# A change to a kernel

A Trainium2 kernel in Tile. Each change is traced through the code before it is run; then its result is given, and at the end why.

## The inputs

From the reference program:

~~~python
D_MODEL = 1024
BATCH = 1
SEQ = 256
DEPTH = 1
N_META = 16
BLOCK = 128
PAD_FRONT = BLOCK - N_META
N_HEADS = 8
QK_NOPE = 64
QK_ROPE = 32
V_DIM = 64
Q_LORA = 256
KV_LORA = 128
ROPE_THETA = 10000.0
ATTN_SCALE = (QK_NOPE + QK_ROPE) ** -0.5
ATTN_WIDTH = N_HEADS * V_DIM
CONV_DIM = 512
CONV_GROUPS = 8
CONV_W = 3
MIX_WIDTH = ATTN_WIDTH + CONV_DIM
IN_COLS = Q_LORA + KV_LORA + QK_ROPE + 3 * CONV_DIM
SPLITS = [Q_LORA, Q_LORA + KV_LORA, Q_LORA + KV_LORA + QK_ROPE,
          Q_LORA + KV_LORA + QK_ROPE + CONV_DIM, Q_LORA + KV_LORA + QK_ROPE + 2 * CONV_DIM]
N_GROUPS = 4
EXPERTS_PER_GROUP = 8
N_EXPERTS = N_GROUPS * EXPERTS_PER_GROUP
TOP_K = 2
D_FF = 256
EPS = 1e-6
NEG_INF = -1e30
CHUNK = 64
Q_BLOCK = 128
DA_HEADS = 4
DA_HEAD_DIM = 64
DA_V_DIM = 2 * DA_HEAD_DIM
DA_WIDTH = DA_HEADS * DA_V_DIM
ALIBI_MAX = 8.0
RET_HEADS = 4
RET_QK_DIM = 64
RET_V_DIM = 128
RET_WIDTH = RET_HEADS * RET_V_DIM
MIX_WIDTH_2 = DA_WIDTH + RET_WIDTH
DA_V_COLS = DA_WIDTH
def setup_inputs(seed=0):
    out = dict(first_inputs(seed))
    for name, value in second_inputs(seed + 1).items():
        if name != "x":
            out[name + "_2"] = value
    return out
def setup_inputs(seed=0):
    import zlib
    import numpy as np
    out = dict(_drawn_inputs(seed))
    spreads = {}
    factors = {'b_group_router': 3.972,
     'attn_norm_g_2': 2.908,
     'da_lambda_q2_2': 7.501,
     'da_lambda_k2_2': 5.629,
     'da_subln_g_2': 7.81,
     'ffn_norm_g_2': 3.974,
     'router_group_b_2': 8.0,
     'router_expert_b_2': 8.0,
     'final_norm_g_2': 8.045,
     'da_lambda_q1_2': 8.0}
    for name, (base, spread) in spreads.items():
        noise = np.random.default_rng([zlib.crc32(name.encode()), seed]).standard_normal(out[name].shape)
        drawn = base * np.exp(spread * noise) if base else spread * noise
        out[name] = __import__('jax').numpy.asarray(drawn.astype(out[name].dtype))
    for name, factor in factors.items():
        out[name] = (out[name] * factor).astype(out[name].dtype)
    return out
~~~

## The kernel

This version passes the check below. Parts that the changes do not touch are left out, as marked.

~~~python
import collections
import math
from contextlib import ExitStack
import numpy as np
import concourse.bass as bass
import concourse.tile as tile
from concourse import mybir
from concourse._compat import with_exitstack
F32 = mybir.dt.float32
F32R = mybir.dt.float32r
BF = mybir.dt.bfloat16
I32 = mybir.dt.int32
U32 = mybir.dt.uint32
AF = mybir.ActivationFunctionType
OP = mybir.AluOpType
AX = mybir.AxisListType
PSUM = bass.MemoryType.PSUM
D = 1024
T = 256
NM = 16
TA = T + NM
EPS = 1e-6
NEG = -1e30
NSLOT = 24
CH = 2048
ZA = 416
C = 64
def _consts():
    p = np.arange(128)
    c = {}
    c["ident"] = np.eye(128)
    c["iota"] = np.broadcast_to(np.arange(256), (128, 256))
    c["pslot"] = p[:, None] + 128.0 * np.arange(16)[None, :]
    c["goff"] = np.broadcast_to(256.0 * np.arange(8), (128, 8))
    c["eoff"] = np.broadcast_to(float(C) * np.arange(32), (128, 32))
    c["gid"] = np.broadcast_to(np.arange(32) // 8, (128, 32))
    c["before"] = (p[:, None] < p[None, :]).astype(float)
    tri = np.where(p[None, :] <= p[:, None], 0.0, NEG)
    c["mask"] = np.concatenate([np.zeros((128, 144)), tri], 1)
    c["freq"] = np.broadcast_to(
        (np.float32(1.0) / np.power(np.float32(10000.0), np.arange(0, 32, 2, dtype=np.float32) / np.float32(32))),
        (128, 16))
    c["mpos"] = (p - 16.0)[:, None]
    dist = np.abs(p[:, None] - p[None, :]).astype(float)
    dist = np.where(p[None, :] // 64 <= p[:, None] // 64, dist, 1e32)
    c["dist"] = np.concatenate([128.0 + p[:, None] - p[None, :], dist], 1)
    c["heads"] = (p[:, None] // 16 == np.arange(512)[None, :] // 64).astype(float)
    rel = np.arange(256)[None, :] - p[:, None]
    for h in range(4):
        g = math.log1p(-2.0 ** (-5.0 - h))
        c[f"dec{h}"] = np.where(rel >= 0, np.exp(g * np.maximum(rel, 0)), 0.0)
    return {k: np.ascontiguousarray(v, np.float32) for k, v in c.items()}
CONST_GROUPS = [["ident", "iota", "pslot", "goff", "eoff", "gid"], ["mask", "freq", "mpos", "before"],
                ["dist", "dec0", "dec1", "dec2", "dec3"], ["heads"]]
SMALL = [("qn", 2), ("kvn", 1), ("aon", 4), ("con", 4), ("cw", 12), ("pmn", 8), ("sub", 1),
         ("gn1", 8), ("an2", 8), ("gn2", 8), ("br1", 40), ("br2", 40)]
def _offsets(items):
    off, r = 0, {}
    for n, w in items:
        r[n] = (off, w)
        off += w
    return r, off
def layout(i):
# ... lines 64 to 77 left out
    o["wukv"] = ukv
    o["wo"] = kt(g("w_out")).reshape(128, 4, CH).transpose(1, 0, 2)
    o["sgu"] = np.concatenate([kt(g("w_sh_gate")), kt(g("w_sh_up"))], 2).reshape(128, 2, CH).transpose(1, 0, 2)
    o["sd"] = kt(g("w_sh_down")).reshape(128, 2048)
    def experts(wg, wu, wd, fw):
        kc = CH // (4 * fw)
        gu = np.concatenate([wg, wu], 2)
        gu = gu.reshape(16, 2, 8 // kc, kc, 128, 2 * fw).transpose(0, 2, 4, 3, 1, 5).reshape(16, 8 // kc, 128, CH)
        dn = wd.reshape(16, 2, fw // 256, 2, 128, 2, 512).transpose(0, 5, 2, 4, 3, 1, 6)
        return gu, dn.reshape(16, fw // 128, 128, CH)
    o["gu1"], o["dn1"] = experts(g("w_gate"), g("w_up"), g("w_down"), 256)
    o["gu2"], o["dn2"] = experts(g("expert_w_gate_2"), g("expert_w_up_2"), g("expert_w_down_2"), 512)
    w = kt(g("w_in_2"))
    nat = lambda a: w[:, :, a:a + 512].reshape(128, 2, CH).transpose(1, 0, 2)
    tr = lambda a: w[:, :, a:a + 512].reshape(128, 8, 2, 2, 128).transpose(2, 0, 3, 1, 4).reshape(2, 128, CH)
    o["wi2"] = np.stack([nat(2560), tr(0), tr(512), nat(1024), tr(1536), nat(2048)])
    o["wo2"] = kt(g("w_out_2")).reshape(128, 4, CH).transpose(1, 0, 2)
    o["wr"] = np.stack([np.concatenate([kt(g(a)), np.zeros((128, 8, 4), np.float32), kt(g(b))], 2).reshape(128, 320)
                        for a, b in (("w_group_router", "w_expert_router"),
                                     ("router_group_w_2", "router_expert_w_2"))])
    o["rows"] = np.stack([g("post_mix_norm"), g("pre_ffn_norm"), g("post_ffn_norm"), g("ffn_norm_g_2"),
                          f["final_norm_g_2"]])
    col = lambda v, n: v.reshape(n, 128).T
    row = lambda v: np.broadcast_to(v.reshape(1, -1), (128, v.size))
    pad = np.full((128, 4), NEG, np.float32)
    sm = {
        "qn": col(g("q_norm"), 2), "kvn": col(g("kv_norm"), 1), "aon": col(g("attn_out_norm"), 4),
        "con": col(g("conv_out_norm"), 4), "cw": g("conv_w").reshape(3, 4, 128).transpose(2, 1, 0).reshape(128, 12),
        "pmn": col(g("pre_mix_norm"), 8), "sub": col(g("da_subln_g_2"), 1),
        "gn1": col(g("pre_ffn_norm"), 8), "an2": col(g("attn_norm_g_2"), 8), "gn2": col(g("ffn_norm_g_2"), 8),
        "br1": np.concatenate([row(g("b_group_router")), pad, row(g("b_expert_router"))], 1),
        "br2": np.concatenate([row(g("router_group_b_2")), pad, row(g("router_expert_b_2"))], 1),
    }
    o["lam"] = np.concatenate([row(g(f"da_lambda_{n}_2")) for n in ("q1", "k1", "q2", "k2")], 1)
    o["small"] = np.concatenate([sm[n] for n, _ in SMALL], 1)
    cs = _consts()
    for n, grp in enumerate(CONST_GROUPS):
        o[f"c{n}"] = np.concatenate([cs[k] for k in grp], 1)
    return {k: np.ascontiguousarray(v) for k, v in o.items()}
class Builder:
    def __init__(self, ctx, tc, a, out):
        self.ctx, self.tc, self.nc, self.a, self.out = ctx, tc, tc.nc, a, out
        self.P = ctx.enter_context(tc.tile_pool(name="keep", bufs=1))
        self.S = ctx.enter_context(tc.tile_pool(name="slots", bufs=1))
        self.empty = collections.deque(range(NSLOT))
        self.held = {}
        self.T = ctx.enter_context(tc.tile_pool(name="temps", bufs=2))
        self.ps = ctx.enter_context(tc.tile_pool(name="banks", bufs=8, space=PSUM))
        cs = {k: v.shape[1] for k, v in _consts().items()}
        self.coff = [_offsets([(k, cs[k]) for k in grp]) for grp in CONST_GROUPS]
        self.soff, self.sn = _offsets(SMALL)
    def slot(self, shape, name, dt=F32):
        i = self.empty.popleft()
        t = self.S.tile(shape, dt, name=name, tag=f"s{i}")
        self.held[id(t)] = (i, t)
        return t
    def free(self, *tiles):
        for t in tiles:
            self.empty.append(self.held.pop(id(t))[0])
    def bank(self):
        return self.ps.tile([128, 512], F32, name="bank")
    def tmp(self, shape, name, dt=F32, bufs=1):
        return self.T.tile(shape, dt, name=name, bufs=bufs)
    def chunk(self, ap):
        t = self.slot([128, CH], "chunk")
        n = ap.shape[-1]
        self.nc.sync.dma_start(t[:, :n], ap)
        return t
    def const(self, t, n, eng):
        offs, w = self.coff[n]
        eng.dma_start(t[:, :w], self.a[f"c{n}"])
        return {k: t[:, o:o + w] for k, (o, w) in offs.items()}
    def rows(self, first, n):
        t = self.slot([128, n, D], "rows")
        r = self.a["rows"]
        self.nc.sync.dma_start(t, bass.AP(tensor=r.tensor, offset=r.offset + first * D, ap=[[0, 128], [D, n], [1, D]]))
        return t
    def rsqrt(self, v, n):
        r = self.tmp([128, 8], "rs", bufs=4)[:, :n]
        self.nc.gpsimd.tensor_tensor(r, v, self.mhalf[:, :n], op=OP.pow)
        return r
    def rms(self, ss, n, width):
        v = self.tmp([128, 8], "ms", bufs=3)
        self.nc.vector.tensor_scalar(v[:, :n], ss, 1.0 / width, EPS, op0=OP.mult, op1=OP.add)
        return self.rsqrt(v[:, :n], n)
    def sumsq(self, eng, out, x, j):
        if eng == "act":
            self.nc.scalar.activation(j, x, AF.Square, accum_out=out)
        else:
            self.nc.vector.scalar_tensor_tensor(j, x, 1.0, x, op0=OP.mult, op1=OP.mult, accum_out=out)
    def evac(self, n, out, in_, scale=None):
        if n % 2:
            if scale is None:
                self.nc.vector.tensor_copy(out, in_)
            else:
                self.nc.vector.tensor_scalar(out, in_, scale, None, op0=OP.mult)
        else:
            self.nc.scalar.activation(out, in_, AF.Copy, scale=1.0 if scale is None else scale)
    def setup(self):
        nc, P, a = self.nc, self.P, self.a
        self.h = P.tile([128, 2, D], F32, name="h")
# ... lines 179 to 182 left out
        self.k = self.const(P.tile([128, self.coff[0][1]], F32, name="const0"), 0, nc.scalar)
        self.small = P.tile([128, self.sn], F32, name="small")
        nc.scalar.dma_start(self.small, a["small"])
        self.pos = P.tile([128, 2], I32, name="pos")
        nc.scalar.dma_start(self.pos, a["pos"])
        self.s = {k: self.small[:, o:o + w] for k, (o, w) in self.soff.items()}
        self.bef = P.tile([128, 128], BF, name="bef")
        self.onesb = P.tile([128, 128], BF, name="onesb")
        self.ones = P.tile([128, 2], F32, name="ones")
        self.ehalf = P.tile([128, 32], BF, name="ehalf")
        self.GS = P.tile([128, 1024], F32R, name="GS")
        self.mhalf = P.tile([128, 8], F32, name="mhalf")
        nc.gpsimd.memset(self.mhalf, -0.5)
    def late_setup(self, before):
        nc = self.nc
        nc.gpsimd.tensor_copy(self.bef, before)
        nc.gpsimd.tensor_scalar(self.ehalf, self.k["eoff"], 1.0 / 128, None, op0=OP.mult)
        nc.gpsimd.memset(self.onesb, 1.0)
        nc.gpsimd.memset(self.ones, 1.0)
    def squares(self, ss, x, t, junk, halves=(0, 1)):
        for e in halves:
            sl = slice(e * 512, e * 512 + 512)
            self.sumsq("act", ss[:, t, e:e + 1], x[:, t, sl], junk[:, sl])
    def root(self, r, ss, t):
        V = self.nc.vector
        V.tensor_scalar(ss[:, t, 2:3], ss[:, t, 0:1], 1.0 / D, EPS, op0=OP.mult, op1=OP.add)
        V.scalar_tensor_tensor(ss[:, t, 3:4], ss[:, t, 1:2], 1.0 / D, ss[:, t, 2:3], op0=OP.mult, op1=OP.add)
        self.nc.gpsimd.tensor_tensor(r[:, t:t + 1], ss[:, t, 3:4], self.mhalf[:, 0:1], op=OP.pow)
    def norms(self):
        return self.tmp([128, 2, 4], "nss", bufs=3), self.tmp([128, 2], "nr", bufs=3)
    def spread(self, p, r, n=128):
        self.nc.tensor.transpose(p, r.to_broadcast([n, 128]), self.k["ident"][:n, :n])
    def mixer1(self):
        nc, a, s = self.nc, self.a, self.s
        V, A, PE = nc.vector, nc.scalar, nc.tensor
# ... lines 218 to 221 left out
        def sub(shape):
            n = int(np.prod(shape[1:]))
            v = gen[:shape[0], off[0]:off[0] + n]
            off[0] += n
            if len(shape) == 2:
                return v
            names = "abcd"[:len(shape) - 1]
            return v.rearrange(f"p ({' '.join(names)}) -> p {' '.join(names)}",
                               **{c: d for c, d in zip(names[1:], shape[2:])})
        self.late_setup(k1["before"])
        xT = [self.slot([128, 4, TA], "xT"), self.slot([128, 4, TA], "xT")]
# ... lines 233 to 239 left out
        xs = self.slot([128, 2, D], "xs")
        ss = sub([128, 4])
# ... lines 242 to 292 left out
        V.tensor_scalar(posf, posf, 16.0, None, op0=OP.add)
# ... lines 294 to 299 left out
        V.tensor_scalar(nn, nn, big, None, op0=OP.add)
# ... lines 301 to 314 left out
        def rope(dst, src, cosb, sinb, n):
            u = ru[:, :32 * n].rearrange("p (a b c) -> p a b c", b=2, c=16)
            v = rv[:, :32 * n].rearrange("p (a b c) -> p a b c", b=2, c=16)
            V.tensor_tensor(u, src, cosb, op=OP.mult)
            V.tensor_tensor(v, src, sinb, op=OP.mult)
            V.tensor_tensor(dst[:, :, 0], u[:, :, 0], v[:, :, 1], op=OP.subtract)
            V.tensor_tensor(dst[:, :, 1], u[:, :, 1], v[:, :, 0], op=OP.add)
# ... lines 322 to 325 left out
        def conv(i, done):
            for j in range(2):
                ck = self.chunk(a["wc"][2 * i + j])
                w = ck.rearrange("p (m k c) -> p m k c", m=2, k=8)
                for m in range(2):
                    p = bank()
                    for k in range(8):
                        PE.matmul(p[:, :258], w[:, m, k], x_(k, NM - 2, TA), start=k == 0, stop=k == 7)
                    done(2 * j + m, p[:, :258])
                self.free(ck)
# ... lines 336 to 405 left out
        scale = float(np.float32((64 + 32) ** -0.5))
        P0 = self.slot([128, 8, 144], "P0")
        P1 = [self.slot([128, 4, TA], "P1"), self.slot([128, 4, TA], "P1")]
        P = lambda t, j: P0[:, j] if t == 0 else P1[j // 4][:, j % 4]
# ... lines 410 to 431 left out
        mT = self.slot([128, 8, T], "mT")
        cw = s["cw"]
        y = mT[:, 4:8]
        def conv_done(m, p):
            V.tensor_scalar(y[:, m], u[:, m, 0:T], cw[:, 3 * m:3 * m + 1], None, op0=OP.mult)
            for j in (1, 2):
                V.scalar_tensor_tensor(y[:, m], u[:, m, j:j + T], cw[:, 3 * m + j:3 * m + j + 1], y[:, m],
                                       op0=OP.mult, op1=OP.add)
            V.tensor_tensor(y[:, m], p[:, 2:258], y[:, m], op=OP.mult)
            A.activation(u[:, m, 0:T], y[:, m], AF.Square)
            A.activation(y[:, m], y[:, m], AF.Copy, scale=s["con"][:, m:m + 1])
            t, e = divmod(m, 2)
            V.reciprocal(sm[:, t, 4 * e:4 * e + 4], sm[:, t, 4 * e:4 * e + 4])
            for j in range(4 * e, 4 * e + 4):
                V.tensor_scalar(P(t, j), P(t, j), sm[:, t, j:j + 1], None, op0=OP.mult)
        conv(2, conv_done)
        self.free(*xT)
        mix = self.slot([128, 2, D], "mix")
        tot = sub([128, T])
        ra = []
        def feat_tot(sq):
            V.tensor_reduce(tot, sq.rearrange("p k t -> p t k"), axis=AX.X, op=OP.add)
        def feat_rstd(r=None):
            p = bank()
            for t in range(2):
                PE.matmul(p[:, t:t + 1], tot[:, t * 128:t * 128 + 128], self.ones[:, 0:1], start=True, stop=True)
            if r is None:
                return self.rms(p[:, 0:2], 2, 512)
            q = sub([128, 2])
            V.tensor_tensor(q, r, r, op=OP.mult)
            V.tensor_tensor(q, p[:, 0:2], q, op=OP.mult)
            f = self.rms(q, 2, 512)
            V.tensor_tensor(f, f, r, op=OP.mult)
            return f
        def w_out(t, c, cks):
            pc = [bank(), bank()]
            for e in range(2):
                for k in range(4):
                    PE.matmul(pc[e], mT[:, 4 * c + k, t * 128:t * 128 + 128],
                              cks[k // 2][:, (k % 2) * D + e * 512:(k % 2) * D + e * 512 + 512],
                              start=k == 0, stop=k == 3)
                if c == 0 and t == 0 and e == 0:
                    ra.append(feat_rstd())
            return pc
        pT = self.slot([128, 2, 8, 128], "pT")
        sqa = self.slot([128, 4, T], "sqa")
        def turn_p(t):
            for e in range(2):
                hs = range(4 * e, 4 * e + 4)
                for kb in range(t + 1):
                    p = bank()
                    for j in hs:
                        PE.transpose(p[:, (j % 4) * 128:(j % 4) * 128 + 128],
                                     P(t, j)[:, NM + kb * 128:NM + kb * 128 + 128], id_)
                    self.evac(kb, pT[:, kb, 4 * e:4 * e + 4], p.rearrange("p (a b) -> p a b", b=128))
                src = P0[:, 4 * e:4 * e + 4, 0:NM] if t == 0 else P1[e][:, :, 0:NM]
                A.activation(pm[t][0][:, 64 * e:64 * e + 64].rearrange("p (h m) -> p h m", m=NM), src, AF.Copy)
            p = bank()
            PE.transpose(p[:, 0:128], pm[t][0], id_)
            self.evac(1, pm[t][1], p[:, 0:128])
        def attend(t):
            po = bank()
            for i in range(4):
                PE.matmul(po[:, i * 128:i * 128 + 128], vm[:, i * 128:i * 128 + 128], pm[t][1], start=True, stop=False)
                for e in range(2):
                    j = 2 * i + e
                    o = po[e * 64:e * 64 + 64, i * 128:i * 128 + 128]
                    for kb in range(t + 1):
                        PE.matmul(o, v[:, kb, j * 64:j * 64 + 64], pT[:, kb, j], start=False, stop=kb == t)
            pv = po.rearrange("p (m q) -> p m q", q=128)
            V.tensor_tensor(mT[:, 0:4, t * 128:t * 128 + 128], pv, s["aon"][:, :, None].to_broadcast([128, 4, 128]),
                            op=OP.mult)
            A.activation(sqa[:, :, t * 128:t * 128 + 128], pv, AF.Square)
        feat_tot(u[:, :, 0:T])
        turn_p(0)
        rc = feat_rstd(rx[:, 0:2])
        self.free(u)
        woc = [self.chunk(a["wo"][j]) for j in (2, 3)]
        def conv_out(t):
            for e, p in enumerate(w_out(t, 1, woc)):
                A.activation(mix[:, t, e * 512:e * 512 + 512], p, AF.Copy, scale=rc[:, t:t + 1])
        conv_out(0)
        attend(0)
        turn_p(1)
        self.free(P0, *P1)
        conv_out(1)
        self.free(*woc)
        attend(1)
        feat_tot(sqa)
        self.free(pT, v, cT)
        g1 = self.rows(0, 2)
        woa = [self.chunk(a["wo"][j]) for j in (0, 1)]
        pa = [w_out(t, 0, woa) for t in range(2)]
        self.free(*woa, gen, mT)
        moe = MoE(self, 1, g1[:, 1])
        ss, r = self.norms()
        def mixed(t):
            for e in range(2):
                me = mix[:, t, e * 512:e * 512 + 512]
                V.scalar_tensor_tensor(me, pa[t][e], ra[0][:, t:t + 1], me, op0=OP.mult, op1=OP.add)
            self.squares(ss, mix, t, moe.xg[:, t])
            self.root(r, ss, t)
            for e in range(2):
                sl = slice(e * 512, e * 512 + 512)
                V.tensor_tensor(mix[:, t, sl], mix[:, t, sl], g1[:, 0, sl], op=OP.mult)
            for e in range(2):
                sl = slice(e * 512, e * 512 + 512)
                V.scalar_tensor_tensor(h[:, t, sl], mix[:, t, sl], r[:, t:t + 1], h[:, t, sl], op0=OP.mult, op1=OP.add)
        mixed(0)
        moe.turn(0)
        moe.squares(0)
        mixed(1)
        moe.root(0)
        moe.logits(0)
        moe.shared_in(0)
        moe.pick(0)
        moe.turn(1)
        moe.squares(1)
        moe.root(1)
        moe.logits(1)
        moe.place(0)
        moe.shared_in(1)
        moe.pick(1)
        moe.split(0)
        moe.shared_act(0)
        moe.split(1)
        moe.shared_act(1)
        moe.shared_out(0)
        moe.place(1)
        moe.rest(1)
        moe.shared_out(1)
        self.free(mix, sqa, g1, moe.xg, moe.xT)
        return moe
    def between(self, moe):
        ss, r = self.norms()
        made = {}
        def after(e):
            if e == 0:
                made["rows"], made["xs"], made["junk"] = self.rows(2, 1), self.slot([128, 2, D], "xs"), self.slot(
                    [128, 2, D], "junk")
            sl = slice(e * 512, e * 512 + 512)
            for t in range(2):
                self.squares(ss, moe.acc, t, made["junk"][:, t], (e,))
                self.nc.vector.tensor_tensor(made["xs"][:, t, sl], moe.acc[:, t, sl], made["rows"][:, 0, sl], op=OP.mult)
        self.link = moe.acc, made, ss, r
        return after
    def mixer2(self):
        nc, a, s = self.nc, self.a, self.s
        V, A, PE = nc.vector, nc.scalar, nc.tensor
        id_, h, bank = self.k["ident"], self.h, self.bank
        acc, made, ss, r = self.link
        rows, xs, junk = made["rows"], made["xs"], made["junk"]
        xT = self.slot([128, 8, T], "xT")
        ss2, r2 = self.norms()
        for t in range(2):
            self.root(r, ss, t)
        for t in range(2):
            for e in range(2):
                sl = slice(e * 512, e * 512 + 512)
                V.scalar_tensor_tensor(h[:, t, sl], xs[:, t, sl], r[:, t:t + 1], h[:, t, sl], op0=OP.mult, op1=OP.add)
                p = bank()
                for k in range(4):
                    PE.transpose(p[:, k * 128:k * 128 + 128], h[:, t, e * 512 + k * 128:e * 512 + k * 128 + 128], id_)
                for k in range(4):
                    A.activation(xT[:, 4 * e + k, t * 128:t * 128 + 128], p[:, k * 128:k * 128 + 128], AF.Copy,
                                 scale=s["an2"][:, 4 * e + k:4 * e + k + 1])
        for t in range(2):
            self.squares(ss2, h, t, junk[:, t])
            self.root(r2, ss2, t)
        self.free(acc, rows, xs, junk)
        misc = self.slot([128, 2048], "misc2")
        qz = self.slot([128, 4, 2, T], "qz")
        qrz = self.slot([128, 2, 2, T], "qrz")
        for z in (qz, qrz):
            nc.gpsimd.memset(z[64:128, :, 0], 0.0)
            nc.gpsimd.memset(z[0:64, :, 1], 0.0)
        lam = self.tmp([128, 8], "lam")
        lj = misc[:, 0:64]
# ... lines 610 to 617 left out
        def nat(i, out, f):
            p = [bank(), bank()]
            w = [self.chunk(a["wi2"][i, j]) for j in range(2)]
            for t in range(2):
                for k in range(8):
                    PE.matmul(p[t], xT[:, k, t * 128:t * 128 + 128], w[k // 4][:, k % 4 * 512:k % 4 * 512 + 512],
                              start=k == 0, stop=k == 7)
                A.activation(out[:, t], p[t], f, scale=r2[:, t:t + 1])
            self.free(*w)
        def tra(i, done):
            for j in range(2):
                ck = self.chunk(a["wi2"][i, j])
                w = ck.rearrange("p (m k c) -> p m k c", m=2, k=8)
                for m in range(2):
                    p = bank()
                    for k in range(8):
                        PE.matmul(p[:, :T], w[:, m, k], xT[:, k], start=k == 0, stop=k == 7)
                    done(2 * j + m, p[:, :T])
                self.free(ck)
# ... lines 637 to 645 left out
        def put_q(m, p):
            for e in range(2):
                hf = slice(64 * e, 64 * e + 64)
                V.scalar_tensor_tensor(qz[hf, m, e], p[hf], 0.125, rb[hf], op0=OP.mult, op1=OP.mult)
# ... lines 650 to 654 left out
        P = [self.slot([128, 4, 2, 128], "P0"), self.slot([128, 2, 2, 256], "P1"), self.slot([128, 2, 2, 256], "P1")]
# ... lines 656 to 684 left out
        def put_r(m, p):
            if m < 2:
                for e in range(2):
                    hf = slice(64 * e, 64 * e + 64)
                    V.tensor_tensor(qrz[hf, m, e], p[hf], rb[hf], op=OP.mult)
            else:
                V.scalar_tensor_tensor(krT[:, m - 2], p, 0.125, rb, op0=OP.mult, op1=OP.mult)
        tra(4, put_r)
# ... lines 693 to 706 left out
        vr = self.slot([128, 2, 512], "vr")
        nat(5, vr, AF.Copy)
        self.free(xT)
        aT = [self.slot([128, 1, 4, 128], "aT0"), self.slot([128, 2, 4, 128], "aT1")]
        o = [self.slot([128, 2, 512], "o"), self.slot([128, 2, 512], "o")]
        mT = self.slot([128, 8, T], "mT")
        ssh = misc[:, 96:112].rearrange("p (c t j) -> p c t j", c=2, t=2)
        po = {}
        heads = lambda x: x.rearrange("p (j e) -> p j e", e=128)
        def normed(c, t):
            oc = o[c][:, t]
            A.activation(oc, po[c, t], AF.Square)
            V.tensor_reduce(ssh[:, c, t], heads(oc), axis=AX.X, op=OP.add)
            r = self.rms(ssh[:, c, t], 4, 128)
            V.tensor_tensor(heads(oc), heads(po[c, t]), r[:, :, None].to_broadcast([128, 4, 128]), op=OP.mult)
            if c:
                V.tensor_tensor(oc, oc, gs[:, t], op=OP.mult)
        def turned(c, t):
            p = bank()
            for j in range(4):
                PE.transpose(p[:, j * 128:j * 128 + 128], o[c][:, t, j * 128:j * 128 + 128], id_)
            A.activation(mT[:, 4 * c:4 * c + 4, t * 128:t * 128 + 128], p.rearrange("p (j q) -> p j q", q=128), AF.Copy,
                         scale=1.0 if c else lam[:, 5:6])
        for t in range(2):
            po[1, t] = bank()
            for j in range(4):
                sl = slice(j * 128, j * 128 + 128)
                PE.matmul(po[1, t][:, sl], s0[:, j, t * 128:t * 128 + 128], vr[:, 0, sl], start=True, stop=t == 0)
                if t:
                    PE.matmul(po[1, t][:, sl], s1[:, j], vr[:, 1, sl], start=False, stop=True)
            normed(1, t)
        for t in range(2):
            for kb in range(t + 1):
                p = bank()
                for j in range(4):
                    PE.transpose(p[:, j * 128:j * 128 + 128], pt(t, j)[:, 0, kb * 128:kb * 128 + 128], id_)
                A.activation(aT[t][:, kb], p.rearrange("p (j q) -> p j q", q=128), AF.Copy)
            po[0, t] = bank()
            for j in range(4):
                sl = slice(j * 128, j * 128 + 128)
                for kb in range(t + 1):
                    PE.matmul(po[0, t][:, sl], aT[t][:, kb, j], v[:, kb, sl], start=kb == 0, stop=kb == t)
            normed(0, t)
        self.free(*P, *aT, v, vr, s0, s1, gs, misc)
        rows = self.rows(3, 1)
        moe = MoE(self, 2, rows[:, 0])
        wo = {c: [self.chunk(a["wo2"][2 * c + j]) for j in range(2)] for c in (1, 0)}
        pw = {}
        def w_out(t, c, halves=(0, 1)):
            for e in halves:
                if c == 1:
                    pw[t, e] = bank()
                for k in range(4):
                    PE.matmul(pw[t, e], mT[:, 4 * c + k, t * 128:t * 128 + 128],
                              wo[c][k // 2][:, (k % 2) * D + e * 512:(k % 2) * D + e * 512 + 512],
                              start=c == 1 and k == 0, stop=c == 0 and k == 3)
        def added(t, e):
            he = h[:, t, e * 512:e * 512 + 512]
            V.tensor_tensor(he, he, pw[t, e], op=OP.add)
            moe.squares(t, (e,))
        turned(1, 0)
        turned(1, 1)
        w_out(0, 1)
        turned(0, 0)
        w_out(0, 0)
        turned(0, 1)
        added(0, 0)
        added(0, 1)
        w_out(1, 1)
        moe.turn(0)
        moe.root(0)
        w_out(1, 0, (0,))
        moe.logits(0)
        w_out(1, 0, (1,))
        self.free(*wo[1], *wo[0])
        moe.split(0)
        moe.pick(0)
        added(1, 0)
        added(1, 1)
        moe.turn(1)
        moe.root(1)
        moe.place(0)
        moe.logits(1)
        moe.split(1)
        moe.pick(1)
        moe.place(1)
        moe.rest(1)
        self.free(mT, rows, *o, moe.xg, moe.xT)
        return moe
    def ending(self):
        ss, r = self.norms()
        made = {}
        def after(e):
            if e == 0:
                made["rows"], made["out"] = self.rows(4, 1), self.slot([128, 2, D], "out")
            for t in range(2):
                self.squares(ss, self.h, t, made["out"][:, t], (e,))
        self.link = made, ss, r
        return after
    def final(self):
        nc, V = self.nc, self.nc.vector
        h = self.h
        made, ss, r = self.link
        grow, o = made["rows"][:, 0], made["out"]
        for t in range(2):
            self.root(r, ss, t)
        for t in range(2):
            for e in range(2):
                sl = slice(e * 512, e * 512 + 512)
                V.scalar_tensor_tensor(o[:, t, sl], h[:, t, sl], r[:, t:t + 1], grow[:, sl], op0=OP.mult, op1=OP.mult)
                (nc.sync, nc.scalar)[e].dma_start(self.out[t * 128:t * 128 + 128, sl], o[:, t, sl])
class MoE:
    def __init__(self, b, n, grow):
        self.b, self.n, self.grow = b, n, grow
        self.FW = 256 if n == 1 else 512
        self.FC = self.FW // 128
        self.xg = b.slot([128, 2, D], "xg")
        self.xhi = b.slot([128, 2, D], "xhi", F32R)
        self.xlo = b.slot([128, 2, D], "xlo", F32R)
        self.xT = b.slot([128, 8, T], "xT")
        misc = b.slot([128, 2048], "misc")
        self.misc = misc
        self.Rc, self.Wc, self.E = (misc[:, i * 512:i * 512 + 512] for i in range(3))
        self.off = 1536
        self.hids = b.slot([128, 4, 512], "hids")
        self.acc = b.slot([128, 2, D], "acc") if n == 1 else b.h
        self.wr = self.Wc[:, 0:320].rearrange("p (k c) -> p k c", c=40)
        b.nc.sync.dma_start(self.Wc[:, 0:320], b.a["wr"][n - 1])
        self.pl = b.bank()
        self.pr = b.bank()
        self.ss, self.r = b.norms()
        self.lg = self.part(2, 40)
        self.mk = self.part(32)
        self.el = self.part(32)
        self.M = self.part(2, 2, 32)
        self.ov = self.part(32)
        self.rank = self.part(2, 32)
        self.g8 = self.part(2, 8)
        self.top = self.part(2, 8)
        self.gi = self.part(8).bitcast(U32)
        self.idx = self.part(2, 8).bitcast(U32)
        self.Mb = self.part(2, 16).bitcast(BF)
        self.slot = self.part(2, 2)
        self.sgs = self.part(8, 2, 2)
        self.G = b.GS[:, 0:512].rearrange("p (t s) -> p t s", t=2)
        self.pg = {}
    def part(self, *shape):
        n = int(np.prod(shape))
        v = self.misc[:, self.off:self.off + n]
        self.off += n
        if len(shape) == 1:
            return v
        names = "abc"[:len(shape)]
        return v.rearrange(f"p ({' '.join(names)}) -> p {' '.join(names)}", **dict(zip(names[1:], shape[1:])))
    def squares(self, t, halves=(0, 1)):
        self.b.squares(self.ss, self.b.h, t, self.xhi[:, t], halves)
    def root(self, t):
        self.b.root(self.r, self.ss, t)
    def turn(self, t, halves=(0, 1)):
        b = self.b
        g = b.s[f"gn{self.n}"]
        for j in halves:
            p = b.bank()
            for k in range(4):
                b.nc.tensor.transpose(p[:, k * 128:k * 128 + 128],
                                      b.h[:, t, (4 * j + k) * 128:(4 * j + k) * 128 + 128], b.k["ident"])
            b.nc.vector.tensor_tensor(self.xT[:, 4 * j:4 * j + 4, t * 128:t * 128 + 128],
                                      p.rearrange("p (k t) -> p k t", t=128),
                                      g[:, 4 * j:4 * j + 4, None].to_broadcast([128, 4, 128]), op=OP.mult)
    def logits(self, t):
        b = self.b
        p = self.pl[:, t * 40:t * 40 + 40]
        for k in range(8):
            b.nc.tensor.matmul(p, self.xT[:, k, t * 128:t * 128 + 128], self.wr[:, k], start=k == 0, stop=k == 7)
        b.nc.vector.scalar_tensor_tensor(self.lg[:, t], p, self.r[:, t:t + 1], b.s[f"br{self.n}"],
                                         op0=OP.mult, op1=OP.add)
    def pick(self, t):
        b = self.b
        V, PE = b.nc.vector, b.nc.tensor
        lg, g8, gi, idx = self.lg[:, t], self.g8[:, t], self.gi, self.idx[:, t]
        V.max(g8, lg[:, 0:8])
        V.max_index(gi, g8, lg[:, 0:8])
        V.tensor_tensor(self.mk, b.k["gid"], gi[:, 0:1].to_broadcast([128, 32]), op=OP.not_equal)
        V.scalar_tensor_tensor(self.el, self.mk, NEG, lg[:, 8:40], op0=OP.mult, op1=OP.add)
        V.max(self.top[:, t], self.el)
        V.max_index(idx, self.top[:, t], self.el)
        V.tensor_tensor(self.M[:, t], b.k["iota"][:, None, 0:32].to_broadcast([128, 2, 32]),
                        idx[:, 0:2, None].to_broadcast([128, 2, 32]), op=OP.is_equal)
        V.tensor_tensor(self.Mb[:, t], self.M[:, t, 0], self.M[:, t, 1], op=OP.add)
        R = self.pr[:, t * 32:t * 32 + 32]
        PE.matmul(R, b.onesb, b.ehalf, start=True, stop=False)
        if t:
            PE.matmul(R, b.onesb, self.Mb[:, 0], start=False, stop=False)
        PE.matmul(R, b.bef, self.Mb[:, t], start=False, stop=True)
    def place(self, t):
        b = self.b
        V = b.nc.vector
        R = self.pr[:, t * 32:t * 32 + 32]
        V.scalar_tensor_tensor(self.ov, R, float(-C), b.k["eoff"], op0=OP.add, op1=OP.is_ge)
        V.scalar_tensor_tensor(self.ov, self.ov, 1e6, R, op0=OP.mult, op1=OP.add)
        for a in range(2):
            V.scalar_tensor_tensor(self.mk, self.M[:, t, a], 1.0, self.ov, op0=OP.mult, op1=OP.mult,
                                   accum_out=self.slot[:, t, a:a + 1])
        self.onehot(t, self.slot[:, t])
        V.tensor_tensor(self.rank[:, t], R, b.k["eoff"], op=OP.subtract)
    def onehot(self, t, s):
        V, io = self.b.nc.vector, self.b.k["iota"]
        E = self.E[:, t * 256:t * 256 + 256]
        V.tensor_scalar(E, io, s[:, 0:1], None, op0=OP.is_equal)
        V.scalar_tensor_tensor(self.G[:, t], io, s[:, 1:2], E, op0=OP.is_equal, op1=OP.add)
    def split(self, t):
        b = self.b
        for e in range(2):
            sl = slice(e * 512, e * 512 + 512)
            b.nc.gpsimd.tensor_tensor(self.xg[:, t, sl], b.h[:, t, sl], self.grow[:, sl], op=OP.mult)
        for e in range(2):
            sl = slice(e * 512, e * 512 + 512)
            x, hi, lo = self.xg[:, t, sl], self.xhi[:, t, sl], self.xlo[:, t, sl]
            if t == 0:
                b.nc.scalar.activation(x, x, AF.Copy, scale=self.r[:, t:t + 1])
                b.nc.scalar.activation(hi, x, AF.Copy)
                b.nc.gpsimd.tensor_tensor(lo, x, hi.bitcast(F32), op=OP.subtract)
            else:
                b.nc.scalar.activation(hi, x, AF.Copy, scale=self.r[:, t:t + 1])
    def rest(self, t):
        b = self.b
        for e in range(2):
            sl = slice(e * 512, e * 512 + 512)
            b.nc.vector.scalar_tensor_tensor(self.xlo[:, t, sl], self.xg[:, t, sl], self.r[:, t:t + 1],
                                             self.xhi[:, t, sl].bitcast(F32), op0=OP.mult, op1=OP.subtract)
    def shared_in(self, t):
        b = self.b
        if t == 0:
            self.sgu = [b.chunk(b.a["sgu"][j]) for j in range(2)]
        self.pg[t] = b.bank()
        for k in range(8):
            b.nc.tensor.matmul(self.pg[t], self.xT[:, k, t * 128:t * 128 + 128],
                               self.sgu[k // 4][:, (k % 4) * 512:(k % 4) * 512 + 512], start=k == 0, stop=k == 7)
        if t:
            b.free(*self.sgu)
    def shared_act(self, t):
        b = self.b
        hs, r = self.hids[:, t, 0:256], self.r[:, t:t + 1]
        b.nc.scalar.activation(hs, self.pg[t][:, 0:256], AF.Silu, scale=r)
        b.nc.vector.scalar_tensor_tensor(hs, self.pg[t][:, 256:512], r, hs, op0=OP.mult, op1=OP.mult)
    def shared_out(self, t):
        b = self.b
        hs, hT = self.hids[:, t, 0:256], self.hids[:, t, 256:512]
        if t == 0:
            self.sdn = b.chunk(b.a["sd"])
        p = b.bank()
        for f in range(2):
            b.nc.tensor.transpose(p[:, f * 128:f * 128 + 128], hs[:, f * 128:f * 128 + 128], b.k["ident"])
        b.nc.scalar.activation(hT, p[:, 0:256], AF.Copy)
        for e in range(2):
            p = b.bank()
            for f in range(2):
                b.nc.tensor.matmul(p, hT[:, f * 128:f * 128 + 128],
                                   self.sdn[:, f * D + e * 512:f * D + e * 512 + 512], start=f == 0, stop=f == 1)
            b.nc.scalar.activation(self.acc[:, t, e * 512:e * 512 + 512], p, AF.Copy)
        if t:
            b.free(self.sdn)
    def weights(self):
        b = self.b
        V, A, PE = b.nc.vector, b.nc.scalar, b.nc.tensor
        for t in range(2):
            PE.matmul(self.pr[:, 64:96], b.onesb, self.Mb[:, t], start=t == 0, stop=t == 1)
        V.tensor_tensor(self.sgs, self.slot[:, None].to_broadcast([128, 8, 2, 2]),
                        b.k["goff"][:, :, None, None].to_broadcast([128, 8, 2, 2]), op=OP.subtract)
        cnt = b.tmp([128, 1], "cnt")
        V.tensor_reduce(cnt, self.pr[:, 64:96], axis=AX.X, op=OP.max)
# ... lines 978 to 983 left out
        V.tensor_scalar(ngm, self.g8[:, :, 0], -1.0, None, op0=OP.mult)
        V.tensor_tensor(dv, self.top[:, :, 1], self.top[:, :, 0], op=OP.subtract)
        A.activation(ev, dv, AF.Exp)
        for t in range(2):
            A.activation(eq[:, t], self.lg[:, t, 0:4], AF.Exp, bias=ngm[:, t:t + 1], accum_out=gs[:, t:t + 1])
        V.tensor_tensor(gw, gs, ev, op=OP.mult)
        V.tensor_tensor(gw, gs, gw, op=OP.add)
# ... lines 991 to 993 left out
    def run(self, after):
        b, n = self.b, self.n
        nc, tc, a = b.nc, b.tc, b.a
        V, A, PE = nc.vector, nc.scalar, nc.tensor
        id_, kc, bank, tmp = b.k["ident"], b.k, b.bank, b.tmp
        FW, FC = self.FW, self.FC
        gu_d, dn_d = a[f"gu{n}"], a[f"dn{n}"]
        kpc = CH // (4 * FW)
        xhi, xlo, hids, acc, G = self.xhi, self.xlo, self.hids, self.acc, self.G
        Rc, Wc, E, M, rank, slot = self.Rc, self.Wc, self.E, self.M, self.rank, self.slot
        def slots(again):
# ... lines 1005 to 1008 left out
            if again:
                V.tensor_scalar(b1, rank, 0.0, 1e6, op0=OP.is_lt, op1=OP.mult)
                V.tensor_tensor(b0, b0, b1, op=OP.add)
            V.tensor_tensor(b0, b0, kc["eoff"][:, None, :].to_broadcast([128, 2, 32]), op=OP.add)
            V.tensor_tensor(prod, M, b0[:, :, None, :].to_broadcast([128, 2, 2, 32]), op=OP.mult)
            V.tensor_reduce(slot, prod, axis=AX.X, op=OP.add)
            V.tensor_tensor(self.sgs, slot[:, None].to_broadcast([128, 8, 2, 2]),
                            kc["goff"][:, :, None, None].to_broadcast([128, 8, 2, 2]), op=OP.subtract)
        def slot_rows(src, dst):
            p = bank()
            for t in range(2):
                for e in range(2):
                    b.spread(p[:, e * T + t * 128:e * T + t * 128 + 128], src[:, t, e:e + 1])
            A.activation(dst, p, AF.Copy)
        def onehot(g):
            for t in range(2):
                self.onehot(t, self.sgs[:, g, t])
        def gather():
            xe = b.slot([128, 8, 256], "xe")
            for j in range(4):
                p = bank()
                for k in (2 * j, 2 * j + 1):
                    o = p[:, (k % 2) * 256:(k % 2) * 256 + 256]
                    for x in (xhi, xlo):
                        for t in range(2):
                            PE.matmul(o, x[:, t, k * 128:k * 128 + 128], G[:, t], start=t == 0 and x is xhi,
                                      stop=t == 1 and x is xlo)
                b.evac(j, xe[:, 2 * j:2 * j + 2], p.rearrange("p (a b) -> p a b", b=256))
            return xe
        def gate_up(xe, pair, load, done):
            g = [bank() for _ in range(FW // 256)]
            pp = pair % 2
            for k in range(8):
                if k % kpc == 0:
                    ck = load(gu_d[pair, k // kpc])
                    c = ck.rearrange("p (k e f) -> p k e f", e=2, f=2 * FW)
                for i in range(FW // 256):
                    for e in range(2):
                        PE.matmul(g[i][e * 64:e * 64 + 64],
                                  xe[:, k, pp * 128 + e * 64:pp * 128 + e * 64 + 64],
                                  c[:, k % kpc, e, i * 512:i * 512 + 512], start=k == 0, stop=k == 7)
                if k % kpc == kpc - 1:
                    done(ck)
            hid = hids[:, pp, :FW]
            up = g[0][:, 256:512] if FW == 256 else g[1]
            A.activation(hid, g[0][:, :FW], AF.Silu)
            V.tensor_tensor(hid, hid, up, op=OP.mult)
            return hid
        def hid_t(hid, pair):
            hT = hids[:, 2 + pair % 2, :FW]
            p = bank()
            for f in range(FC):
                PE.transpose(p[:, f * 128:f * 128 + 128], hid[:, f * 128:f * 128 + 128], id_)
            A.activation(hT, p[:, :FW], AF.Copy)
            return hT
        def down(pair, hT, load, done, first=None):
            S = b.GS[:, 512 + (pair % 2) * 256:768 + (pair % 2) * 256]
# ... lines 1066 to 1071 left out
            for i in range(2):
                y = bank()
                for q in range(FC // 2):
                    ck = load(dn_d[pair, i * (FC // 2) + q])
                    if first and i and q == FC // 2 - 1:
                        first(S, ys)
# ... lines 1078 to 1083 left out
                    done(ck)
                A.activation(ys[:, 0, i], y, AF.Copy, scale=wc)
                V.scalar_tensor_tensor(ys[:, 1, i], y, wc, ys[:, 0, i].bitcast(F32), op0=OP.mult, op1=OP.subtract)
            return S, ys
        def scatter(S, ys, halves=(0, 1)):
            for e in halves:
                for t in range(2):
                    p = bank()
                    for i in range(2):
                        PE.matmul(p, S[:, t * 128:t * 128 + 128], ys[:, i, e], start=i == 0, stop=i == 1)
                    o = acc[:, t, e * 512:e * 512 + 512]
                    V.tensor_tensor(o, o, p, op=OP.add)
                if e:
                    b.free(ys)
        def experts(load, done, main=False):
            xe = {0: gather()}
            if main:
                self.weights()
            hT = None
            for p in range(16):
                g = p // 2
                if p % 2 == 0 and g < 7:
                    onehot(g + 1)
                hid = gate_up(xe[g], p, load, done)
                if p == 0 and main:
                    slot_rows(slot, Rc)
# ... lines 1110 to 1122 left out
        def overflow():
# ... lines 1124 to 1127 left out
            loads = [0]
            def load_over(ap):
                t = ov[loads[0] % 2]
                loads[0] += 1
                nc.gpsimd.dma_start(t, ap)
                return t
# ... lines 1134 to 1151 left out
        def first(S, ys):
            scatter(S, ys, (0,))
            after(0)
# ... lines 1155 to 1163 left out
    moe = b.mixer1()
# ... lines 1165 to 1167 left out
    moe = b.mixer2()
# ... lines 1169 to 1175 left out
def store(self):
    self.nc.scalar.dma_start(self.out.rearrange("(t p) d -> p t d", p=128), self.h)
Builder.store = store
def kernel(**inputs):
# ... lines 1180 to 1183 left out
    for name, v in layout(inputs).items():
        arrays[f"in_{name}_dram"] = v
        a[name] = nc.dram_tensor(f"in_{name}_dram", v.shape, mybir.dt.from_np(v.dtype), kind="ExternalInput").ap()
    out = nc.dram_tensor("out_0_dram", (T, D), F32, kind="ExternalOutput").ap()
# ... lines 1188 to 1192 left out
~~~

## The check

Each version is built for the chip and then run in the instruction-level simulator with its race detector on. The run must end, and the outputs must be finite and agree with the reference within bounds. A version can fail by a data race, a semaphore race, a deadlock, NaN or inf, wrong values, a read of memory that it has not written, or a refusal by the build. The simulator fills memory that was never written with NaN and refuses most reads of bytes that still belong to an earlier tile. Tile gives a tile its slot at its first write; tiles of one tag take their slots in the order in which the code first writes them, while other ready work may be reordered; a deadlock over slots is found when the kernel is built.

## Change 1, to the kernel above

~~~diff
--- before.py
+++ after.py
@@ -95,8 +95,7 @@
     o["wr"] = np.stack([np.concatenate([kt(g(a)), np.zeros((128, 8, 4), np.float32), kt(g(b))], 2).reshape(128, 320)
                         for a, b in (("w_group_router", "w_expert_router"),
                                      ("router_group_w_2", "router_expert_w_2"))])
-    o["rows"] = np.stack([g("post_mix_norm"), g("pre_ffn_norm"), g("post_ffn_norm"), g("ffn_norm_g_2"),
-                          f["final_norm_g_2"]])
+    o["rows"] = np.stack([g("post_mix_norm"), g("post_ffn_norm"), f["final_norm_g_2"]])
     col = lambda v, n: v.reshape(n, 128).T
     row = lambda v: np.broadcast_to(v.reshape(1, -1), (128, v.size))
     pad = np.full((128, 4), NEG, np.float32)
@@ -121,6 +120,7 @@
         self.S = ctx.enter_context(tc.tile_pool(name="slots", bufs=1))
         self.empty = collections.deque(range(NSLOT))
         self.held = {}
+        self.ready = collections.deque()
         self.T = ctx.enter_context(tc.tile_pool(name="temps", bufs=2))
         self.ps = ctx.enter_context(tc.tile_pool(name="banks", bufs=8, space=PSUM))
         cs = {k: v.shape[1] for k, v in _consts().items()}
@@ -138,7 +138,11 @@
         return self.ps.tile([128, 512], F32, name="bank")
     def tmp(self, shape, name, dt=F32, bufs=1):
         return self.T.tile(shape, dt, name=name, bufs=bufs)
+    def ahead(self, *aps):
+        self.ready.extend([self.load(ap) for ap in aps])
     def chunk(self, ap):
+        return self.ready.popleft() if self.ready else self.load(ap)
+    def load(self, ap):
         t = self.slot([128, CH], "chunk")
         n = ap.shape[-1]
         self.nc.sync.dma_start(t[:, :n], ap)
@@ -519,17 +523,17 @@
         attend(1)
         feat_tot(sqa)
         self.free(pT, v, cT)
-        g1 = self.rows(0, 2)
+        g1 = self.rows(0, 1)
         woa = [self.chunk(a["wo"][j]) for j in (0, 1)]
         pa = [w_out(t, 0, woa) for t in range(2)]
         self.free(*woa, gen, mT)
-        moe = MoE(self, 1, g1[:, 1])
+        moe = MoE(self, 1)
         ss, r = self.norms()
         def mixed(t):
             for e in range(2):
                 me = mix[:, t, e * 512:e * 512 + 512]
                 V.scalar_tensor_tensor(me, pa[t][e], ra[0][:, t:t + 1], me, op0=OP.mult, op1=OP.add)
-            self.squares(ss, mix, t, moe.xg[:, t])
+            self.squares(ss, mix, t, moe.xhi[:, t])
             self.root(r, ss, t)
             for e in range(2):
                 sl = slice(e * 512, e * 512 + 512)
@@ -541,6 +545,7 @@
         moe.turn(0)
         moe.squares(0)
         mixed(1)
+        self.free(sqa, mix, g1)
         moe.root(0)
         moe.logits(0)
         moe.shared_in(0)
@@ -551,6 +556,7 @@
         moe.logits(1)
         moe.place(0)
         moe.shared_in(1)
+        self.free(moe.xT)
         moe.pick(1)
         moe.split(0)
         moe.shared_act(0)
@@ -560,14 +566,13 @@
         moe.place(1)
         moe.rest(1)
         moe.shared_out(1)
-        self.free(mix, sqa, g1, moe.xg, moe.xT)
         return moe
     def between(self, moe):
         ss, r = self.norms()
         made = {}
         def after(e):
             if e == 0:
-                made["rows"], made["xs"], made["junk"] = self.rows(2, 1), self.slot([128, 2, D], "xs"), self.slot(
+                made["rows"], made["xs"], made["junk"] = self.rows(1, 1), self.slot([128, 2, D], "xs"), self.slot(
                     [128, 2, D], "junk")
             sl = slice(e * 512, e * 512 + 512)
             for t in range(2):
@@ -748,8 +753,7 @@
                     PE.matmul(po[0, t][:, sl], aT[t][:, kb, j], v[:, kb, sl], start=kb == 0, stop=kb == t)
             normed(0, t)
         self.free(*P, *aT, v, vr, s0, s1, gs, misc)
-        rows = self.rows(3, 1)
-        moe = MoE(self, 2, rows[:, 0])
+        moe = MoE(self, 2)
         wo = {c: [self.chunk(a["wo2"][2 * c + j]) for j in range(2)] for c in (1, 0)}
         pw = {}
         def w_out(t, c, halves=(0, 1)):
@@ -770,6 +774,7 @@
         turned(0, 0)
         w_out(0, 0)
         turned(0, 1)
+        self.free(*o)
         added(0, 0)
         added(0, 1)
         w_out(1, 1)
@@ -778,7 +783,7 @@
         w_out(1, 0, (0,))
         moe.logits(0)
         w_out(1, 0, (1,))
-        self.free(*wo[1], *wo[0])
+        self.free(*wo[1], *wo[0], mT)
         moe.split(0)
         moe.pick(0)
         added(1, 0)
@@ -791,14 +796,14 @@
         moe.pick(1)
         moe.place(1)
         moe.rest(1)
-        self.free(mT, rows, *o, moe.xg, moe.xT)
+        self.free(moe.xT)
         return moe
     def ending(self):
         ss, r = self.norms()
         made = {}
         def after(e):
             if e == 0:
-                made["rows"], made["out"] = self.rows(4, 1), self.slot([128, 2, D], "out")
+                made["rows"], made["out"] = self.rows(2, 1), self.slot([128, 2, D], "out")
             for t in range(2):
                 self.squares(ss, self.h, t, made["out"][:, t], (e,))
         self.link = made, ss, r
@@ -816,11 +821,10 @@
                 V.scalar_tensor_tensor(o[:, t, sl], h[:, t, sl], r[:, t:t + 1], grow[:, sl], op0=OP.mult, op1=OP.mult)
                 (nc.sync, nc.scalar)[e].dma_start(self.out[t * 128:t * 128 + 128, sl], o[:, t, sl])
 class MoE:
-    def __init__(self, b, n, grow):
-        self.b, self.n, self.grow = b, n, grow
+    def __init__(self, b, n):
+        self.b, self.n = b, n
         self.FW = 256 if n == 1 else 512
         self.FC = self.FW // 128
-        self.xg = b.slot([128, 2, D], "xg")
         self.xhi = b.slot([128, 2, D], "xhi", F32R)
         self.xlo = b.slot([128, 2, D], "xlo", F32R)
         self.xT = b.slot([128, 8, T], "xT")
@@ -918,21 +922,12 @@
         b = self.b
         for e in range(2):
             sl = slice(e * 512, e * 512 + 512)
-            b.nc.gpsimd.tensor_tensor(self.xg[:, t, sl], b.h[:, t, sl], self.grow[:, sl], op=OP.mult)
-        for e in range(2):
-            sl = slice(e * 512, e * 512 + 512)
-            x, hi, lo = self.xg[:, t, sl], self.xhi[:, t, sl], self.xlo[:, t, sl]
-            if t == 0:
-                b.nc.scalar.activation(x, x, AF.Copy, scale=self.r[:, t:t + 1])
-                b.nc.scalar.activation(hi, x, AF.Copy)
-                b.nc.gpsimd.tensor_tensor(lo, x, hi.bitcast(F32), op=OP.subtract)
-            else:
-                b.nc.scalar.activation(hi, x, AF.Copy, scale=self.r[:, t:t + 1])
+            b.nc.scalar.activation(self.xhi[:, t, sl], b.h[:, t, sl], AF.Copy, scale=self.r[:, t:t + 1])
     def rest(self, t):
         b = self.b
         for e in range(2):
             sl = slice(e * 512, e * 512 + 512)
-            b.nc.vector.scalar_tensor_tensor(self.xlo[:, t, sl], self.xg[:, t, sl], self.r[:, t:t + 1],
+            b.nc.vector.scalar_tensor_tensor(self.xlo[:, t, sl], b.h[:, t, sl], self.r[:, t:t + 1],
                                              self.xhi[:, t, sl].bitcast(F32), op0=OP.mult, op1=OP.subtract)
     def shared_in(self, t):
         b = self.b
@@ -1033,7 +1028,13 @@
                         for t in range(2):
                             PE.matmul(o, x[:, t, k * 128:k * 128 + 128], G[:, t], start=t == 0 and x is xhi,
                                       stop=t == 1 and x is xlo)
-                b.evac(j, xe[:, 2 * j:2 * j + 2], p.rearrange("p (a b) -> p a b", b=256))
+                gain = b.s[f"gn{n}"][:, 2 * j:2 * j + 2]
+                if j % 2:
+                    V.tensor_tensor(xe[:, 2 * j:2 * j + 2], p.rearrange("p (a b) -> p a b", b=256),
+                                    gain[:, :, None].to_broadcast([128, 2, 256]), op=OP.mult)
+                else:
+                    for k in range(2):
+                        A.activation(xe[:, 2 * j + k], p[:, k * 256:k * 256 + 256], AF.Copy, scale=gain[:, k:k + 1])
             return xe
         def gate_up(xe, pair, load, done):
             g = [bank() for _ in range(FW // 256)]
~~~

### Trace

**1. The hunks.**
- `layout`: `rows` shrinks from five rows to three: 0 = `post_mix_norm`, 1 = `post_ffn_norm`, 2 = `final_norm_g_2`.
- `Builder.__init__`, `ahead`, `chunk`, `load`: a deque `ready`, and `chunk` takes from it when it is not empty.
- `mixer1`: `g1` is one row; `MoE` has no `grow`; the squares junk is `moe.xhi[:, t]`; `sqa, mix, g1` and `moe.xT` are freed earlier; the free at the end goes.
- `between`: `rows(1, 1)`. `ending`: `rows(2, 1)`.
- `mixer2`: `rows(3, 1)` goes; `*o` and `mT` are freed at new places.
- `MoE.__init__`: slot `xg` goes.
- `split`: only one ScalarE write per half, into `xhi`. `rest`: reads `b.h` in place of `xg`.
- `gather`: the evacuation multiplies by `gn{n}`.

**2. Row indices.** `rows(first, n)` reads from offset `first * D`. `rows(0, 1)` gives `post_mix_norm`, used as `g1[:, 0, sl]` in `mixed`; shape [128, 1, 1024] has index 0. `rows(1, 1)` gives `post_ffn_norm`, which `after` in `between` multiplies in, as old row 2 did. `rows(2, 1)` gives the final norm, as old row 4 did. The largest offset ends at 3·D, the length of the array. The indices agree.

**3. `ready`.** Can `chunk` hand out the wrong weights? No printed line calls `ahead`, so `self.ready` is empty and `chunk` falls to `self.load(ap)`, whose body is the old one. Nothing changes on the printed lines.

**4. Junk in `xhi`.** `mixed(0)` has `self.squares(ss, mix, 0, moe.xhi[:, 0])`, a ScalarE Square into 512 columns of an F32R tile. `moe.squares(0)` then writes the same bytes as junk, and `split(0)` overwrites them with the real value. For t = 1 the order is `mixed(1)`, `moe.squares(1)`, `split(1)`. All are ScalarE writes, and the last one in each half is that of `split`. `MoE.squares` already used this tile as junk. Closed by `activation(self.xhi[:, t, sl], b.h[:, t, sl], ...)` coming last.

**5. Early frees in `mixer1`.** `free(sqa, mix, g1)` stands after `mixed(1)`. `sqa` is last read by `feat_tot(sqa)`; `mix` and `g1` last by `mixed(1)`. `free(moe.xT)` stands after `shared_in(1)`; its readers `logits(0)`, `logits(1)`, `shared_in(0)`, `shared_in(1)` all precede it. `shared_in(0)` then takes two chunks, `shared_out(0)` one. The freed indices are appended to the tail of `empty`, and a new tile under such a tag waits only on instructions written before it. No cycle shows.

**6. Early frees in `mixer2`.** Does anything read `o` after `turned(0, 1)`? `turned` runs as (1,0), (1,1), (0,0), (0,1), which covers both `o[0]` and `o[1]` for both t. `w_out` reads `mT`. `mT` is freed after `w_out(1, 0, (1,))`, the last call. `moe.xT` is freed at the end, after `logits(1)`. These hold. Slot demand falls by `xg` and, in `mixer2`, by `rows`, so `empty.popleft()` is not put under more pressure there.

**7. The gain.** `xhi` now holds h·r without the gain. After the gather, the PSUM partition is feature index within block k, and `gn1`/`gn2` are stored by `col(..., 8)`, so column k belongs to block k. For j = 0, `gain` is columns 0:2, and `p[:, 0:256]` takes column 0, `p[:, 256:512]` column 1. For j = 1, VectorE reads one PSUM input and a broadcast SBUF input, both from partition 0. For j = 3, the columns are 6:8, inside width 8. ScalarE takes a [128, 1] scale. Mathematically this equals the former gain on rows.

**8. `split` against `rest`.** Who writes `xlo` now? Old `split(0)` had, under `if t == 0`, `b.nc.gpsimd.tensor_tensor(lo, x, hi.bitcast(F32), op=OP.subtract)`, which wrote `xlo[:, 0]`, while `xlo[:, 1]` was left to `rest(1)`. The new `split` is one line per half and names only `self.xhi`. The one remaining printed writer of `xlo` is `rest(t)`, with output `self.xlo[:, t, sl]`.

The calls of `rest`: in `mixer1`, after `place(1)`, `moe.rest(1)`; in `mixer2`, after `moe.place(1)`, `moe.rest(1)`. No hunk adds `moe.rest(0)`. With t = 1, e = 0 writes columns 0 to 511 of `xlo[:, 1]`, and e = 1 columns 512 to 1023. The 4096 bytes per partition of `xlo[:, 0]` get no write.

**9. Is that half read?** `experts` begins with `xe = {0: gather()}`. In `gather`, j = 0, k = 0: `x is xhi`, t = 0 with start, then t = 1; then `x is xlo`, t = 0: `PE.matmul(o, xlo[:, 0, 0:128], G[:, 0], ...)`. That reads all 128 partitions, columns 0 to 127, of the unwritten half. At j = 3, k = 7, it reads columns 896 to 1023. The whole half is read for every group of experts, in both MoE layers.

Could a left-out line fill it? `run` and `weights` have left-out parts, but they are unchanged, and before this change they had no need to write `xlo[:, 0]`, since `split(0)` did. A `rest(0)` among them in the passing code would have multiplied the already scaled `x` by `r` again. No printed line does the write.

**10. What the bytes hold.** `xlo` gets its slot tag from `empty`, and Tile gives the slot at the first write, here `rest(1)`. The index may be one that an earlier tile used, in which case the bytes of the t = 0 half still belong to that tile and the read is refused. If the index is fresh, the bytes are NaN that was never written. Both are the same class of fault. The write of the other half does not supply the t = 0 bytes.

**11. Weighing.** Steps 2 to 7 close: row indices, junk, frees and gain all hold. Steps 8 and 9 do not: the first gather of the first MoE reads `xlo[:, 0]`, which nothing writes, on every schedule. Neither a build refusal nor a slot deadlock shows in the printed lines. The forecast is a refused read of unwritten or stale memory in the first gather.

Verdict before the run: it reads memory that it has not written, or goes out of bounds (chance of passing: 3 in 100).

### Result

The version read memory that it had not written, or went out of bounds.

~~~text
RuntimeError: Attempt to read data for sbuf tensor xlo_725 (id: 59) accessed memory that's potentially conflicting with
  - qT_391 (line 131, id: 39)
~~~

## Trying a fix

Step 9 found this: the gather's `x is xlo`, t = 0 matmul reads unwritten `xlo[:, 0]`. The message names it `xlo_725` (id 59); `qT_391` (line 131, id 39) is the earlier owner, step 10's reused slot. Both mixers need `rest(0)` after `split(0)`, beside `rest(1)`.

~~~diff
--- before.py
+++ after.py
@@ -565,4 +565,5 @@
         moe.shared_out(0)
         moe.place(1)
+        moe.rest(0)
         moe.rest(1)
         moe.shared_out(1)
@@ -796,4 +797,5 @@
         moe.pick(1)
         moe.place(1)
+        moe.rest(0)
         moe.rest(1)
         self.free(moe.xT)
~~~

Two calls write columns 0 to 1023 of `xlo[:, 0]` before either gather. By then `split(0)` has written `xhi[:, 0]`, and `b.h` and `self.r` are complete for t = 0, so the residual is h·r minus its rounded part. No slot or PSUM bank is added. The remaining risk is a second fault hidden behind the first gather, such as the earlier frees or the gain applied after the gather; steps 5 to 7 make that unlikely. Chance of passing: 90 in 100.

The patched version passed the check.

The pass confirms that `xlo[:, 0]` is now written before it is read in both layers, in the simulator; the patched version was not run on a chip. The patch cures the fault and takes back no part of the change. The t = 0 residual moves from GpSimd to VectorE, beside that of t = 1. The two added lines were tested only together, so neither is proven alone, and no printed line shows another place to mend.

## Why change 1 failed

The check's rule decides: it refuses most reads of bytes that still belong to an earlier tile, and the gather's matmul read is among them. Before the change, the subtract into `lo` under `if t == 0` in `split` protected the first half of `xlo`, and `rest(1)` the second. A chip would be harmed too: by the code, the matmul adds leftover bytes, weighted by `G`, into the gathered rows.

The trace in hindsight. The forecast was right, and steps 8 and 9 decided it. Step 10 left open whether the slot was fresh or reused; the message settles it as reused. Step 9 rested partly on left-out lines of `run` and `weights`; the failing result agrees that none of them writes the half before it is read. The pass of the patched version supports steps 2 to 7 in the simulator.

To carry over. When a change removes a write, list the bytes that it wrote, for each index value, and find for every part that is still read a remaining or added write that comes before the read.
